# A change to a kernel

A Trainium2 kernel in Tile. Each change is traced through the code before it is run; then its result is given, and at the end why.

## The inputs

From the reference program:

~~~python
D_MODEL = 1024
BATCH = 1
SEQ = 256
DEPTH = 1
GRID_W = 64
CTX_LEN = 256
N_HEADS = 6
QK_NOPE_DIM = 128
QK_ROPE_DIM = 64
V_HEAD_DIM = 128
Q_LORA_RANK = 384
KV_LORA_RANK = 256
MLA_WIDTH = N_HEADS * V_HEAD_DIM
FOURIER_GROUPS = 4
FOURIER_GROUP_DIM = 64
FOURIER_WIDTH = FOURIER_GROUPS * FOURIER_GROUP_DIM
MIX_WIDTH = MLA_WIDTH + FOURIER_WIDTH
IN_PROJ_WIDTH = FOURIER_WIDTH + Q_LORA_RANK + KV_LORA_RANK + QK_ROPE_DIM
ROPE_BASE = 10000.0
Q_BLOCK = 128
N_EXPERTS = 32
TOP_K = 4
D_FF = 1024
SWIGLU_LIMIT = 7.0
SWIGLU_ALPHA = 1.702
EXPERT_BLOCK = 128
RMS_EPS = 1e-6
N_MOD = 6
D_A = D_MODEL // 2
GMLP_GROUPS = 4
GMLP_CHUNK = 128
D_B = D_MODEL // 2
CONV_WIDTH = 31
HEAD_DIM = 64
N_HEADS_2 = D_MODEL // 128
D_C = N_HEADS_2 * HEAD_DIM
MOBA_BLOCK = 256
MOBA_TOPK = 3
Q_CHUNK = 128
N_BRANCH = 3
D_BRANCH = 512
W_IN_COLS = 3 * D_A + 3 * D_B + 4 * D_C + N_BRANCH * D_MODEL
ALPHA = (2 * DEPTH) ** 0.25
BETA = (8 * DEPTH) ** -0.25
LN_EPS = 1e-5
DEPTH_3 = 2
N_MOD_3 = 9
def setup_inputs(seed=0):
    out = dict(first_inputs(seed))
    for name, value in second_inputs(seed + 1).items():
        if name != "x":
            out[name + "_2"] = value
    for name, value in third_inputs(seed + 2).items():
        if name != "x":
            out[name + "_3"] = value
    return out
def setup_inputs(seed=0):
    import zlib
    import numpy as np
    out = dict(_drawn_inputs(seed))
    spreads = {}
    factors = {'norm_ffn_post': 2.742,
     'norm_q_lat': 6.343,
     'b_gate': 8.0,
     'b_up': 8.0,
     'b_down': 8.0,
     'mod_b_3': 5.453,
     'norm_g_3': 3.539,
     'pool_scale_3': 6.277,
     'diff_lambda_3': 8.0,
     'diff_subln_g_3': 7.573}
    for name, (base, spread) in spreads.items():
        noise = np.random.default_rng([zlib.crc32(name.encode()), seed]).standard_normal(out[name].shape)
        drawn = base * np.exp(spread * noise) if base else spread * noise
        out[name] = jnp.asarray(drawn.astype(out[name].dtype))
    for name, factor in factors.items():
        out[name] = (out[name] * factor).astype(out[name].dtype)
    return out
~~~

## The kernel

This version passes the check below. Parts that the changes do not touch are left out, as marked.

~~~python
import math
from contextlib import ExitStack, contextmanager
import numpy as np
import concourse.bass as bass
import concourse.tile as tile
from concourse import mybir
F32 = mybir.dt.float32
F32R = mybir.dt.float32r
I32 = mybir.dt.int32
U32 = mybir.dt.uint32
AF = mybir.ActivationFunctionType
OP = mybir.AluOpType
# ... lines 13 to 15 left out
T = 256
D = 1024
KD = 8
NE = 32
# ... lines 20 to 119 left out
def emit(ctx, tc, A, out, dumps=None, upto=99):
    nc = tc.nc
    pe, act, dve, pool, sp = nc.tensor, nc.scalar, nc.vector, nc.gpsimd, nc.sync
    persist = ctx.enter_context(tc.tile_pool(name="persist", bufs=1))
    def pool_of(stack, name):
        return stack.enter_context(tc.tile_pool(name=name, bufs=1, reuse_waits="tile"))
    banks = {}
    def psum_use(stack, mm, ac, md):
        banks["pool"] = stack.enter_context(tc.tile_pool(name="psum", bufs=1, space=PSUM, reuse_waits="tile"))
# ... lines 129 to 131 left out
    def mm_tile(name="mm"):
        return bank("mm", name)
    def ac_tile(name="ac"):
        return bank("ac", name)
# ... lines 136 to 142 left out
    conA_pool_stack = ExitStack()
# ... lines 144 to 159 left out
    def router_constants():
        for n in ("sel", "strict", "iota32", "iota64"):
# ... lines 162 to 178 left out
    def token_sums(ps, k, last, ap, n):
        for i in range(n // 128):
            pe.matmul(ps[:, i:i + 1], ap[:, i * 128:(i + 1) * 128], ones[:, 0:1], start=k == 0 and i == 0,
                      stop=last, skip_group_check=True)
    def token_rows(ps, small, n):
        for i in range(n // 128):
            pe.transpose(ps[:, i * 128:(i + 1) * 128], small[:, i:i + 1].to_broadcast([128, 128]), ident)
        return ps[:, :n]
    def rms_rstd(tp, xs, dim, n, eps=eps6, sqtag=None, sqbufs=1, tile=None, keep=None):
        ps = (tile or mm_tile)("nps")
        for k, ap in enumerate(xs):
            if n == T:
                sq = persist.tile([128, n], F32, name="sq", bufs=2)
            else:
                sq = tp.tile([128, n], F32, name="sq", tag=sqtag, bufs=sqbufs)
            act.activation(sq, ap, AF.Square)
            token_sums(ps, k, k == len(xs) - 1, sq, n)
# ... lines 196 to 198 left out
        act.activation(sm[:, 0:n // 128], ps[:, :n // 128], AF.Sqrt, bias=eps, scale=1.0 / dim)
# ... lines 200 to 206 left out
    def transpose(dst, src):
        pe.transpose(dst, src, ident)
    ringA = persist_ring = ctx.enter_context(tc.tile_pool(name="ringA", bufs=1))
# ... lines 210 to 216 left out
        p, tag, bufs = ring["pat"][ring["n"] % len(ring["pat"])]
# ... lines 218 to 226 left out
    def krows(W, k0, nk):
        return W[k0 * 128:(k0 + nk) * 128, :].rearrange("(k p) n -> p k n", p=128)
    def split(dst_hi, dst_lo, src):
        act.activation(dst_hi, src, AF.Copy)
        dve.tensor_tensor(dst_lo, src, dst_hi.bitcast(F32), op=OP.subtract)
    def mm3(ps, w, xx, start, stop, **kw):
        (whi, wlo), (xhi, xlo) = w, xx
        pe.matmul(ps, whi, xhi, start=start, stop=False, **kw)
        pe.matmul(ps, whi, xlo, start=False, stop=False, **kw)
        return pe.matmul(ps, wlo, xhi, start=False, stop=stop, **kw)
    def v3(ps):
        return ps.rearrange("p (a t) -> p a t", t=T)
    class ModVec:
        def __init__(self, tp, W, c0, ng, cst, bias, dst, nvec, bank, dv=()):
# ... lines 241 to 252 left out
        def step(self):
# ... lines 254 to 258 left out
            elif self.acc is None:
# ... lines 260 to 271 left out
        def finish(self):
            rows = 32 * self.ng
            sb = persist.tile([128, 512], F32, name="modsb", tag="modsb")
            act.activation(sb[:rows], self.ps[:rows], AF.Copy)
            pt = self.bank("modpt")
            for b in range(4):
                pe.transpose(pt[:, b * rows:(b + 1) * rows], sb[:rows, b * 128:(b + 1) * 128], ident[:rows, :rows])
            v = pt[:, :4 * rows].rearrange("p (b j i) -> p j b i", b=4, i=32)
            for i in range(self.nvec):
                dve.tensor_tensor(self.dst(i).rearrange("p (j b) -> p j b", b=4), v[:, :, :, i],
                                  self.bias.rearrange("p (j b) -> p j b", b=4), op=OP.add)
    def phase1():
        with ExitStack() as st:
            p1 = pool_of(st, "p1")
            p1b = pool_of(st, "p1b")
            ssx = persist.tile([128, 2], F32, name="ssx")
            ring_use((p1b, "rawp", 1))
# ... lines 289 to 301 left out
            rs = [rms_rstd(p1, [src[:, k, :] for k in range(KD)], D, T, tile=ac_tile, keep=keep)
                  for src, keep in ((x, ssx), (xc, None))]
            rsb = p1.tile([128, 2, T], F32, name="rsb", tag="kvl")
            for i in range(2):
                act.activation(rsb[:, i], rs[i], AF.Copy)
# ... lines 307 to 319 left out
            def wsplit(src, w, name="w"):
                hl = [p1b.tile([128, 1536], F32R, name=n, tag=n, bufs=2) for n in ("whi", "wlo")]
                k, c = src.shape[1], src.shape[2]
# ... lines 323 to 326 left out
            kvps = [ac_tile("kv0"), ac_tile("kv1")]
            krps, ups = ac_tile("krp"), mm_tile("up")
            qps = [mm_tile("q0"), mm_tile("q1")]
            for c in range(4):
                for kk in range(2):
                    w = wsplit(win[c][:, kk:kk + 1, :], 1024)
                    for t in w:
                        act.activation(t[:, :, 960:], t[:, :, 896:960].bitcast(F32), AF.Copy)
                    k = 2 * c + kk
                    for s, src in ((1, xc), (0, x)):
# ... lines 337 to 339 left out
                        act.activation(hi, t, AF.Identity, bias=mod1[:, s, k:k + 1])
# ... lines 341 to 347 left out
                    mm3(krps, wc(896, 128), h2, f, l)
                    for i in range(2):
                        mm3(kvps[i], wc(640 + 128 * i, 128), h2, f, l)
                    for i in range(3):
                        mm3(qps[i // 2][:, (i % 2) * T:(i % 2) * T + T], wc(256 + 128 * i, 128), hx,
                            f and i % 2 == 0, l, skip_group_check=True)
                    for i in range(2):
                        ht = [t[:, 128 * i:128 * i + 128] for t in hx]
                        mm3(ups[:, i * T:(i + 1) * T], ht, wc(0, 256), f and i == 0, l, skip_group_check=True)
# ... lines 357 to 362 left out
            for i in range(2):
                act.activation(kvl[:, i, :], kvps[i], AF.Copy)
            for i in range(3):
                dve.tensor_copy(ql[:, i, :], qps[i // 2][:, (i % 2) * T:(i % 2) * T + T])
            dve.tensor_copy(kr, v3(krps))
            act.activation(u, v3(ups), AF.Copy)
            kvh = hl_tiles([2, 512])
            qlh = [p1.tile([128, 3, T], F32R, name=n, tag=n) for n in ("qlhi", "qllo")]
            r = rms_rstd(p1b, [kvl[:, i] for i in range(2)], 256, 512, sqtag="ysq", sqbufs=2)
# ... lines 372 to 378 left out
            def rotate(dst, src_sb):
                ps = mm_tile()
# ... lines 381 to 395 left out
            for h in range(6):
                ps = ac_tile("kn")
                for k in range(2):
                    mm3(ps, (wkv[k][0][:, 0, h * 256:h * 256 + 128], wkv[k][1][:, 0, h * 256:h * 256 + 128]),
                        (kvh[0][:, k], kvh[1][:, k]), k == 0, k == 1)
                act.activation(kn[:, h, :], ps, AF.Copy)
            for i in range(4):
                for g in range(2):
                    ps = ac_tile("v")
                    for k in range(2):
# ... lines 406 to 408 left out
                        mm3(ps[:, :384].rearrange("p (h c) -> p h c", h=3), xt, w, k == 0, k == 1)
                    if g:
                        act.activation(vv[:, i, g * 384:(g + 1) * 384], ps[:, :384], AF.Copy)
                    else:
                        dve.tensor_copy(vv[:, i, g * 384:(g + 1) * 384], ps[:, :384])
            for j in range(3):
                w = wsplit(wqr[j], 384)
                ps = mm_tile("qn")
                for i in range(2):
                    for k in range(3):
                        mm3(ps[:, i * T:(i + 1) * T], [t[:, k, 192 * i:192 * i + 128] for t in w],
                            [t[:, k, :] for t in qlh], k == 0, k == 2)
                act.activation(qn[:, 2 * j:2 * j + 2, :], v3(ps), AF.Copy, scale=sc)
                wr = [p1.tile([128, 3, 128], F32R, name=n, tag=n) for n in ("wrhi", "wrlo")]
                for t, d in zip(w, wr):
                    for i in range(2):
                        act.activation(d[:, :, 64 * i:64 * i + 64], t[:, :, 192 * i + 128:192 * i + 192].bitcast(F32),
                                       AF.Copy)
                ps = mm_tile("qr")
                for k in range(3):
                    mm3(ps[:, :T], [t[:, k, :] for t in wr], [t[:, k, :] for t in qlh], k == 0, k == 2)
                qr = p1.tile([128, T], F32, name="qr", bufs=2)
                act.activation(qr, ps[:, :T], AF.Copy, scale=sc)
# ... lines 432 to 439 left out
            mix = hl_tiles([KD, T])
            def four():
                ab = p1.tile([128, 2, 2, T], F32, name="ab", tag="kvl")
                for f in range(2):
                    ps = ac_tile("f1")
# ... lines 445 to 449 left out
                    act.activation(ab[:, f].rearrange("p v t -> p (v t)"), ps, AF.Copy)
                    ps = ac_tile("f2")
# ... lines 452 to 454 left out
                    act.activation(fr, ps[:, :T], AF.Copy)
                    ps = ac_tile("f3")
                    pe.matmul(ps[:, :T], wf[:, f, :], fr, start=True, stop=True)
                    split(mix[0][:, 6 + f, :], mix[1][:, 6 + f, :], ps[:, :T])
            def scores(h):
                b = 64 * (h % 2)
                out = []
                for i in range(2):
                    ps = mm_tile("S")
# ... lines 464 to 466 left out
                    out.append(ps)
                return out
            S = scores(0)
            for h in range(6):
                PT = p1.tile([128, 4, T], F32, name="PT", bufs=2)
                cur, S = S, scores(h + 1) if h < 5 else None
                for i in range(2):
# ... lines 474 to 477 left out
                    act.activation(P, ps, AF.Exp, bias=sm[:, 0:1], accum_out=sm[:, 2:3])
                    dve.reciprocal(sm[:, 3:4], sm[:, 2:3])
                    dve.tensor_scalar(P, P, sm[:, 3:4], None, op0=OP.mult)
                    pt = ac_tile("pt")
                    for k in range(4):
                        transpose(pt[:, k * 128:(k + 1) * 128], P[:, k * 128:(k + 1) * 128])
                    act.activation(PT[:, :, i * 128:(i + 1) * 128], pt.rearrange("p (k q) -> p k q", k=4), AF.Copy)
                ps = ac_tile("av")
                for k in range(4):
                    pe.matmul(ps[:, :T], vv[:, k, h * 128:(h + 1) * 128], PT[:, k, :], start=k == 0, stop=k == 3)
                split(mix[0][:, h, :], mix[1][:, h, :], ps[:, :T])
                if h == 0:
                    four()
            gp = vtile(8)
            dve.tensor_tensor(gp, mod1[:, 0, 16:24], V("norm_attn_post"), op=OP.mult)
            wst = persist.tile([128, KD, 3], F32, name="wst1")
            dve.memset(wst[:, :, 0], 1.0)
            dve.tensor_tensor(wst[:, :, 1], gp, gp, op=OP.mult)
            dve.tensor_copy(wst[:, :, 2], gp)
            router_constants()
            G = vtile(8)
            dve.scalar_tensor_tensor(G, mod1[:, 0, 32:40], 1.0, V("norm_ffn_pre"), op0=OP.add, op1=OP.mult)
            shift = mod1[:, 0, 24:32]
            wr = V("w_router").rearrange("p (k e) -> p k e", e=NE)
            gw, sw = [persist.tile([128, KD, NE], F32, name=n, tag="sq", bufs=2) for n in ("gw", "sw")]
            dve.tensor_tensor(sw, wr, shift[:, :, None].to_broadcast([128, KD, NE]), op=OP.mult)
            rr = persist.tile([128, 512], F32, name="rr", tag="modsb")
            rowc = rr[:, T:T + 2 * NE].rearrange("p (a e) -> p a e", a=2)
            dve.tensor_reduce(rowc[:, 0, :], sw.rearrange("p k e -> p e k"), axis=AX.X, op=OP.add)
            cps = ac_tile("rowc")
            pe.matmul(cps[:, :NE], ones, rowc[:, 0, :], start=True, stop=True)
            dve.tensor_tensor(rowc[:, 1, :], cps[:, :NE], con["b_r"], op=OP.add)
# ... lines 510 to 523 stand in the diff
                if k < KD:
                    c = 128 * (k % 2)
                    ws.append(wsplit(wor[k // 2][:, :, c:c + 128], 128))
# ... lines 527 to 556 stand in the diff
            act.activation(r, v[:, :, 0], AF.Sqrt, bias=eps6, scale=1.0 / D)
            dve.reciprocal(r, r)
            token_rows(rps[:, 0:T], r, T)
            act.activation(rr[:, :T], rps[:, :T], AF.Copy)
            dve.tensor_tensor(bb, v[:, :, 2], r, op=OP.mult)
            dve.scalar_tensor_tensor(bb, bb, 2.0, ssx, op0=OP.mult, op1=OP.add)
            dve.tensor_tensor(cc, v[:, :, 1], r, op=OP.mult)
            dve.tensor_tensor(cc, cc, r, op=OP.mult)
            dve.tensor_tensor(cc, cc, bb, op=OP.add)
            act.activation(r2, cc, AF.Sqrt, bias=eps6, scale=1.0 / D)
# ... lines 567 to 569 left out
            return wo, gp, rr, r2, gw, rowc[:, 1, :], G, shift
    wtiles = {}
    nload = [0]
    def load_upto(n):
        while nload[0] < min(n, 12 * NE):
            e, j = divmod(nload[0], 12)
            W = ("w_gate", "w_up", "w_down")[j // 4]
            wtiles.setdefault(e, [[], [], []])[j // 4].append(load(krows(A[W][e], 2 * (j % 4), 2), 2, 1024))
            nload[0] += 1
    def moe(wo, gp, rr, r2, gw, rowc, G, shift):
        with ExitStack() as st:
            ringB = pool_of(st, "ringB")
            b = [(ringB, "rawb", RB)] * RB
            ring["pat"] = ring["pat"][:NA] + b[NB:] + ring["pat"][NA:] + b[:NB]
            p = pool_of(st, "pm")
            braw = p.tile([128, 3, 512], F32, name="braw", tag="xg")
            sp.dma_start(braw, A["bexp"].rearrange("p (m n) -> p m n", n=512))
            load_upto(NSLOT)
# ... lines 588 to 611 stand in the diff
            dump("x1", x)
            def lows(n):
                for lo, pt, r, hi in pts[n:n + 2]:
# ... lines 615 to 623 stand in the diff
            lg = p.tile([128, 2, 32], F32, name="lgs")
            for i in range(2):
                dve.scalar_tensor_tensor(lg[:, i, :], lps[:, i * 32:(i + 1) * 32], r2[:, i:i + 1], rowc,
                                         op0=OP.mult, op1=OP.add)
            zero = p.tile([128, 512], F32R, name="zero", tag="g")
            pool.memset(zero.bitcast(F32), 0.0)
            m8 = p.tile([128, 2, 8], F32, name="m8")
            i8 = p.tile([128, 2, 8], U32, name="i8")
# ... lines 632 to 642 left out
            for i in range(2):
                dve.tensor_tensor(oh[:, i], con["iota32"][:, None, :].to_broadcast([128, 4, 32]),
                                  f8[:, i, 0:4, None].to_broadcast([128, 4, 32]), op=OP.is_equal)
                lsl = dve.tensor_reduce(sl[:, i, :], oh[:, i].rearrange("p j e -> p e j"), axis=AX.X, op=OP.add)
            rps = ac_tile("rk")
            pe.matmul(rps[:, 0:64], con["strict"], sl.rearrange("p i e -> p (i e)"), start=True, stop=False,
                      skip_group_check=True)
            pe.matmul(rps[:, 32:96].rearrange("p (i e) -> p i e", i=2), ones,
                      sl[:, 0:1, :].to_broadcast([128, 2, 32]), start=False, stop=False, skip_group_check=True)
            pe.matmul(rps[:, 64:96], ones, sl[:, 1, :], start=False, stop=True, skip_group_check=True)
            with tc.issue_after(lsl.ins):
# ... lines 654 to 659 left out
            def gates():
                dve.tensor_tensor(ex, m8[:, :, 0:4], m8[:, :, 0:1].to_broadcast([128, 2, 4]), op=OP.subtract)
# ... lines 662 to 664 left out
                dve.tensor_tensor(ex, ex, es[:, :, 1:2].to_broadcast([128, 2, 4]), op=OP.mult)
                for i in range(2):
                    dve.tensor_tensor(oh[:, i], oh[:, i], ex[:, i, :, None].to_broadcast([128, 4, 32]), op=OP.mult)
                    dve.tensor_reduce(wt[:, i, :], oh[:, i].rearrange("p j e -> p e j"), axis=AX.X, op=OP.add)
            acc = [ac_tile(f"acc{i}") for i in range(3)] + [md_tile("acc3")]
            for t in acc:
                pe.matmul(t, zero[:, 0:128], zero, start=True, stop=False, skip_group_check=True)
            def select(e, s0, sdst, pdst, q=""):
                for i in range(2):
                    if s0:
                        rs = p.tile([128, 1], F32, name="rs", tag="rs" + q, bufs=2)
                        dve.tensor_scalar(rs, rk[:, i, e:e + 1], float(-s0), None, op0=OP.add)
                    else:
                        rs = rk[:, i, e:e + 1]
                    if sdst is not None:
                        dve.tensor_scalar(sdst[:, i, :], con["iota64"][:, :64], rs, None, op0=OP.is_equal)
                    if pdst is not None:
# ... lines 682 to 705 stand in the diff
                    transpose(ps[:, i * 128:(i + 1) * 128], pw[:, i, :])
                act.activation(pet, ps[:, :T], AF.Copy)
            def bias_mm(ps, bs, m):
                pe.matmul(ps, bs, bhl[:, m, :], start=True, stop=False, skip_group_check=True)
            def ffn(e, xg, bs, ahead):
                ps = []
                for m in range(2):
                    t = mm_tile("gu")
                    bias_mm(t, bs, m)
                    for k in range(KD):
                        for hh in range(2):
                            pe.matmul(t[64 * hh:64 * hh + 64, :], xg[:, k, :],
# ... lines 718 to 721 left out
                    ps.append(t)
                return ps
            def swiglu(ps):
                g = p.tile([128, 512], F32, name="g")
                dve.tensor_scalar(g, ps[0], 7.0, None, op0=OP.min)
                s = p.tile([128, 512], F32, name="sg")
                act.activation(s, g, AF.Sigmoid, scale=1.702)
                dve.tensor_tensor(s, s, g, op=OP.mult)
                u = p.tile([128, 512], F32, name="uu")
# ... lines 731 to 733 left out
            def down(e, u, bs, ahead):
                pt = mm_tile("at")
                for b in range(4):
                    transpose(pt[:, b * 128:(b + 1) * 128], u[:, b * 128:(b + 1) * 128])
                at = p.tile([128, 4, 128], F32, name="at")
                act.activation(at, pt.rearrange("p (b s) -> p b s", b=4), AF.Copy)
                y = mm_tile("y")
# ... lines 741 to 749 left out
            def combine(ys, pet, r0, r1):
                for dt in range(KD):
                    pe.matmul(acc[dt // 2][:, (dt % 2) * T:(dt % 2) * T + T], ys[r0:r1, dt * 128:(dt + 1) * 128],
                              pet[r0:r1, :], start=False, stop=False, skip_group_check=True)
            def bias_sel(e, q=""):
                bs = p.tile([128, 128], F32R, name="bs", tag="bs" + q, bufs=1 if q else 2)
                dve.tensor_scalar(bs, con["sel"], float(e), None, op0=OP.is_equal)
                return bs
            def evac_y(y, ys, r0):
                act.activation(ys[r0:r0 + 64, 0:512], y[0:64, :], AF.Copy)
# ... lines 760 to 766 stand in the diff
                    ov = p.tile([128, 2048], F32, name="ov", tag="yx")
                    xg = ov[:, D:D + 512].rearrange("p (k s) -> p k s", k=KD)
                    gather(sel, 64, xg)
                    pet = ov[:, D + 512:D + 512 + T]
                    weighted(pw, pet)
                    bs = bias_sel(e, "o")
                    y = down(e, swiglu(ffn(e, xg, bs, False)), bs, False)
                    ys = ov[:, 0:D]
                    evac_y(y, ys, 0)
# ... lines 776 to 787 stand in the diff
            def weighted_pair(e):
                pw = p.tile([128, 2, 128], F32, name="Sw", tag="Sw")
                for j in range(2):
                    select(e + j, 0, None, pw[:, :, 64 * j:64 * j + 64])
# ... lines 792 to 798 stand in the diff
                cv = nc.values_load(cnt[0:1, e:e + 1], min_val=0, max_val=T)
                overflow(e, cv, 1)
                bs = bias_sel(e)
# ... lines 802 to 807 stand in the diff
                if e % 2 == 0:
                    ys = p.tile([128, D], F32, name="ys")
                    pet = weighted_pair(e)
                if e % 4 == 3 and e + 1 < NE:
                    xg = gather_batch(e // 4 + 1)
                y = down(e, u, bs, True)
                evac_y(y, ys, 64 * (e % 2))
                if e % 2:
                    pend = (ys, pet, 0, 128)
            combine(*pend)
            yx = p.tile([128, KD, T], F32, name="yx", tag="yx")
            gp = vtile(8)
            dve.tensor_tensor(gp, mod1[:, 0, 40:48], V("norm_ffn_post"), op=OP.mult)
# ... lines 821 to 824 left out
            act.activation(rs, r, AF.Copy)
            xhl = hl_tiles([KD, T])
            for k in range(KD):
                dve.scalar_tensor_tensor(yx[:, k, :], ya[k], gp[:, k:k + 1], rs, op0=OP.mult, op1=OP.mult)
# ... lines 829 to 841 left out
    class Weights:
# ... lines 843 to 848 left out
        def get(self, i):
            if i in self.ready:
                return self.ready.pop(i)
# ... lines 852 to 855 left out
            for a, b in ((0, h), (h, k)):
                whi, wlo = [self.p.tile([128, 1024], F32R, name=n, tag=n, bufs=m)[:, :h * c].rearrange(
                    "p (k n) -> p k n", n=c) for n, m in (("whi", NHI), ("wlo", NLO))]
                act.activation(whi, t[:, a:b, :], AF.Copy)
                dve.tensor_tensor(wlo, t[:, a:b, :], whi.bitcast(F32), op=OP.subtract)
                hi.append(whi)
                lo.append(wlo)
# ... lines 863 to 893 left out
    def fm_tiles(W, cis, hl, nk, evacs):
        if not isinstance(cis, (list, tuple)):
            cis, evacs = [cis], [evacs]
        ws = [W.get(ci) for ci in cis]
        pss = [mm_tile() for _ in cis]
        if len(cis) == 1:
            for j in range(2):
                for k in range(nk):
                    mm3(pss[0][:, j * T:(j + 1) * T], wcols(ws[0], k, j), pair(hl, k), k == 0, k == nk - 1)
        else:
            for k in range(nk):
                for w, ps in zip(ws, pss):
                    for j in range(2):
                        mm3(ps[:, j * T:(j + 1) * T], wcols(w, k, j), pair(hl, k), k == 0 and j == 0, k == nk - 1,
                            skip_group_check=True)
        for ps, evac in zip(pss, evacs):
# ... lines 910 to 914 left out
    def tm_mm(w, hl, nk, evac):
        ps = mm_tile()
# ... lines 917 to 924 left out
    def v3(ps):
        return ps.rearrange("p (a t) -> p a t", t=T)
    def ln_stats(tp, tiles, dim, eps, n=T):
        ps = mm_tile("lnm")
# ... lines 929 to 931 left out
        act.activation(sm[:, 0:n // 128], ps[:, :n // 128], AF.Copy, scale=1.0 / dim)
# ... lines 933 to 935 left out
        return rms_rstd(tp, tiles, dim, n, eps=eps)
    def phase2(xhl):
        with ExitStack() as st:
            p = pool_of(st, "p2")
            w2, wb, wo2 = A["w_in_2"], A["w_branch_2"], A["w_out_2"]
            order = {}
            specs = []
            def add(key, ap, k, c):
                order[key] = len(specs)
                specs.append((ap, k, c))
# ... lines 946 to 957 left out
            W = Weights(pw, specs)
# ... lines 959 to 975 left out
            def cp(dst, i, **kw):
                return lambda ps: act.activation(dst[:, 2 * i:2 * i + 2, :], v3(ps), AF.Copy, **kw)
            def cpt(dst, i):
                return lambda ps: act.activation(dst[:, :, 256 * i:256 * i + 256], v3(ps), AF.Copy)
            def fn(dst, i, f):
                return lambda ps: act.activation(dst[:, 2 * i:2 * i + 2, :], v3(ps), f)
# ... lines 982 to 988 left out
            fm_tiles(W, [order["c_q", i] for i in range(2)], xhl, 8, [cp(cq, i, scale=0.125) for i in range(2)])
            for i in range(2):
                fm_tiles(W, order["c_k", i], xhl, 8, cp(ck, i))
            for i in range(2):
                tm_tiles(W, order["c_v", i], xhl, 8, cpt(cv, i))
            att = t4("att")
            dist = cb["dist"].rearrange("p (i k) -> p i k", i=2)
            def attention():
                for j in range(4):
                    aps = ac_tile("attn")
                    PTs = []
                    for hh in range(2):
# ... lines 1001 to 1004 left out
                        pt = ac_tile("pt")
                        ps = ac_tile("S")
                        sm = p.tile([128, 2, 4], F32, name="sm2", bufs=2)
                        for i in range(2):
# ... lines 1009 to 1015 left out
                            act.activation(P[:, :nk], P[:, :nk], AF.Exp, bias=sm[:, i, 0:1], accum_out=sm[:, i, 1:2])
                            dve.reciprocal(sm[:, i, 2:3], sm[:, i, 1:2])
                            dve.tensor_scalar(P[:, :nk], P[:, :nk], sm[:, i, 2:3], None, op0=OP.mult)
                            for k in range(i + 1):
                                transpose(pt[:, k * T + i * 128:k * T + i * 128 + 128], P[:, k * 128:(k + 1) * 128])
                        act.activation(PT[:, 0, :], pt[:, 0:T], AF.Copy)
                        act.activation(PT[:, 1, 128:], pt[:, T + 128:], AF.Copy)
                        PTs.append(PT)
# ... lines 1024 to 1031 left out
                    act.activation(att[:, j, :], aps[:, :T], AF.Copy)
            attn = attention()
            side.append(attn)
# ... lines 1035 to 1037 left out
            for i in range(2):
                fm_tiles(W, order["b_val", i], xhl, 8, cp(bval, i))
            for i in range(2):
                def ev(ps, i=i):
                    g = p.tile([128, 2, T], F32, name="gtmp", bufs=1)
                    act.activation(g, v3(ps), AF.Sigmoid)
                    dve.tensor_tensor(glu[:, 2 * i:2 * i + 2, 30:], g, bval[:, 2 * i:2 * i + 2, :], op=OP.mult)
                fm_tiles(W, order["b_glu", i], xhl, 8, ev)
# ... lines 1046 to 1057 left out
            for i in range(2):
                tm_tiles(W, order["a_v", i], xhl, 8, cpt(av, i))
            cvn = conv()
            side.append(cvn)
            mod0 = mod3_steps(p, [(0, 0)], ())
            side.append(mod0)
            au, bg, cg = t4("au"), t4("bg"), t4("cg")
            for i in range(2):
                fm_tiles(W, order["a_u", i], xhl, 8, cp(au, i))
            for i in range(2):
                def ev(ps, i=i):
                    g = p.tile([128, 2, T], F32, name="gtmp", bufs=1)
                    act.activation(g, v3(ps), AF.Silu)
                    pool.tensor_tensor(au[:, 2 * i:2 * i + 2, :], g, au[:, 2 * i:2 * i + 2, :], op=OP.mult)
                fm_tiles(W, order["a_g", i], xhl, 8, ev)
# ... lines 1073 to 1077 left out
            act.activation(mv[:, :, 2:3], mv[:, :, 1:2], AF.Sqrt, bias=eps5)
# ... lines 1079 to 1084 left out
            for n, dst in (("b_g", bg), ("c_g", cg)):
                for i in range(2):
                    fm_tiles(W, order[n, i], xhl, 8, fn(dst, i, AF.Silu))
            ya = ys_tiles(0)
            for g in range(4):
                ps = ac_tile("z")
# ... lines 1091 to 1094 left out
                dve.tensor_tensor(z, ps[:, :T].rearrange("p (i t) -> p i t", i=2),
                                  rows["sg_b_2"][:, None, g * 128:(g + 1) * 128].to_broadcast([128, 2, 128]), op=OP.add)
# ... lines 1097 to 1100 left out
            def merge_branch(n):
                for c in range(2):
                    gm = p.tile([128, 4, T], F32, name="gm", tag="gm")
                    for i in range(2):
                        fm_tiles(W, order["m", n, 2 * c + i], xhl, 8, fn(gm, i, AF.Sigmoid))
                    yield
                    w = W.get(order["br", n, c])
                    for jj in range(2):
                        ps = mm_tile()
                        for j2 in range(2):
                            for k in range(4):
                                mm3(ps[:, j2 * T:(j2 + 1) * T], wcols(w, k, 2 * jj + j2), pair(yhl[n], k), k == 0, k == 3)
                        o = slice(4 * c + 2 * jj, 4 * c + 2 * jj + 2)
                        gj = gm[:, 2 * jj:2 * jj + 2, :]
                        if n == 0:
                            dve.tensor_tensor(mixed[:, o, :], v3(ps), gj, op=OP.mult)
                        else:
                            dve.tensor_tensor(gj, v3(ps), gj, op=OP.mult)
# ... lines 1119 to 1133 left out
            for k in range(4):
                dve.scalar_tensor_tensor(cacc[:, k, :], cacc[:, k, :], V("cv_ln_g_2", k, 1), r,
                                         op0=OP.mult, op1=OP.mult)
                act.activation(cacc[:, k, :], cacc[:, k, :], AF.Silu, bias=V("cv_ln_b_2", k, 1))
# ... lines 1138 to 1148 left out
            wst = p.tile([128, KD, 4], F32, name="wst")
            dve.memset(wst[:, :, 0], 1.0)
            dve.tensor_tensor(wst[:, :, 1], g, g, op=OP.mult)
            dve.tensor_tensor(wst[:, :, 2], g, b, op=OP.mult)
            dve.tensor_tensor(wst[:, :, 3], b, b, op=OP.mult)
            cps = md_tile("lnc")
            for k in range(KD):
                pe.matmul(cps[:, 0:4], ones, wst[:, k, :], start=k == 0, stop=k == KD - 1)
# ... lines 1157 to 1159 left out
            G = vtile(8)
            dve.scalar_tensor_tensor(G, mod3[:, 0, 8:16], 1.0, V("norm_g_3", 0, 8), op0=OP.add, op1=OP.mult)
            sh = mod3[:, 0, 0:8]
            hps, sps = ac_tile("lns0"), ac_tile("lns")
            v = sps[:, 0:16].rearrange("p (i c) -> p i c", i=2)
            first = [True]
            def shifted(i, srow):
                c = slice(2 * i, 2 * i + 2)
                dve.tensor_tensor(x[:, c, :], x[:, c, :], srow[:, None, :].to_broadcast([128, 2, T]), op=OP.subtract)
                sq = p.tile([128, 2, T], F32, name="lnsq", tag="gtmp", bufs=1)
                act.activation(sq, x[:, c, :], AF.Square)
                for k in range(2):
                    for j in range(2):
                        t = slice(128 * j, 128 * j + 128)
                        for src, o, n in ((x[:, 2 * i + k, t], 0, 3), (sq[:, k, t], 4, 2)):
                            pe.matmul(v[:, j, o:o + n], src, wst[:, 2 * i + k, 0:n], start=first[0],
# ... lines 1176 to 1178 left out
            for i in range(4):
                w = W.get(order["o", i])
                ps = mm_tile()
                for j in range(2):
                    for k in range(KD):
                        mm3(ps[:, j * T:(j + 1) * T], wcols(w, k, j), pair(mhl, k), k == 0, k == KD - 1)
# ... lines 1185 to 1229 left out
    def phase3(hhl):
        with ExitStack() as st:
# ... lines 1232 to 1255 left out
            W = Weights(pw, specs)
# ... lines 1257 to 1259 left out
            last = {}
# ... lines 1261 to 1266 left out
            class Norm:
# ... lines 1268 to 1271 left out
                def add(self, j, ps):
# ... lines 1273 to 1276 left out
                    self.sq[j] = p.tile([128, 2 * T], F32, name="sq2", bufs=4)
# ... lines 1278 to 1287 left out
            def modulate(i, s, norm):
                G = vtile(8)
# ... lines 1290 to 1368 left out
                        ps = ac_tile("pm")
# ... lines 1370 to 1377 left out
            def diff_mix(norm):
# ... lines 1379 to 1394 left out
                sg = p.tile([128, 1], F32, name="sgl")
# ... lines 1396 to 1400 left out
                def head(h):
# ... lines 1402 to 1415 left out
                    pt = ac_tile("pt")
# ... lines 1417 to 1561 left out
~~~

## The check

Each version is built for the chip and then run in the instruction-level simulator with its race detector on. The run must end, and the outputs must be finite and agree with the reference within bounds. A version can fail by a data race, a semaphore race, a deadlock, NaN or inf, wrong values, a read of memory that it has not written, or a refusal by the build. The simulator fills memory that was never written with NaN and refuses most reads of bytes that still belong to an earlier tile. Tile gives a tile its slot at its first write; tiles of one tag take their slots in the order in which the code first writes them, while other ready work may be reordered; a deadlock over slots is found when the kernel is built.

## Change 1, to the kernel above

~~~diff
--- before.py
+++ after.py
@@ -510,14 +510,22 @@
             dve.tensor_tensor(gw, wr, G[:, :, None].to_broadcast([128, KD, NE]), op=OP.mult)
             sps = ac_tile("wos")
             v = sps[:, 0:8].rearrange("p (i c) -> p i c", i=2)
-            wo, sqs, xys = [], [], []
-            def stats(j):
-                for k in (2 * j, 2 * j + 1):
+            wo, parts = [], []
+            def part(k0, n, ps):
+                sq = p1b.tile([128, 512], F32, name="ysq", bufs=2)[:, :n * T]
+                xy = p1b.tile([128, 2, T], F32, name="xy", bufs=2)[:, :n]
+                act.activation(sq, ps, AF.Square)
+                dve.tensor_tensor(xy, x[:, k0:k0 + n, :], v3(ps), op=OP.mult)
+                parts.append((k0, n, sq, xy))
+            def stats():
+                k0, n, sq, xy = parts.pop(0)
+                for j in range(n):
+                    k = k0 + j
                     for i in range(2):
                         c = slice(i * 128, i * 128 + 128)
-                        pe.matmul(v[:, i, 0:2], sqs[j][:, T * (k % 2):T * (k % 2) + T][:, c], wst[:, k, 0:2],
+                        pe.matmul(v[:, i, 0:2], sq[:, j * T:(j + 1) * T][:, c], wst[:, k, 0:2],
                                   start=k == 0 and i == 0, stop=k == KD - 1, skip_group_check=True)
-                        pe.matmul(v[:, i, 2:3], xys[j][:, k % 2, c], wst[:, k, 2:3], start=False, stop=k == KD - 1,
+                        pe.matmul(v[:, i, 2:3], xy[:, j, c], wst[:, k, 2:3], start=False, stop=k == KD - 1,
                                   skip_group_check=True)
             ws = []
             def wo_split(k):
@@ -527,30 +535,29 @@
             wo_split(0)
             wo_split(1)
             preload(AF.Sqrt)
-            for j in range(4):
-                ps = mm_tile("wo")
-                for jj in range(2):
-                    k0 = 2 * j + jj
-                    o = ps[:, jj * T:(jj + 1) * T]
-                    w = ws.pop(0)
-                    with ExitStack() as order:
-                        if k0:
-                            order.enter_context(tc.issue_after(last.ins))
-                        for k in range(KD):
-                            last = mm3(o, [t[:, k, :] for t in w], [t[:, k, :] for t in mix], k == 0, k == KD - 1)
-                    if not jj:
-                        wo_split(k0 + 2)
-                        if j:
-                            stats(j - 1)
-                sq = p1b.tile([128, 512], F32, name="ysq", bufs=2)
-                xy = p1b.tile([128, 2, T], F32, name="xy", bufs=2)
-                act.activation(sq, ps, AF.Square)
-                dve.tensor_tensor(xy, x[:, 2 * j:2 * j + 2, :], v3(ps), op=OP.mult)
-                wo_split(2 * j + 3)
-                sqs.append(sq)
-                xys.append(xy)
-                wo.append(ps)
-            stats(3)
+            for k0 in range(KD):
+                if k0 == KD - 1:
+                    o = ac_tile("wo7")[:, :T]
+                elif k0 % 2:
+                    o = ps[:, T:]
+                else:
+                    ps = mm_tile("wo")
+                    o = ps[:, :T]
+                w = ws.pop(0)
+                with ExitStack() as order:
+                    if k0:
+                        order.enter_context(tc.issue_after(last.ins))
+                    for k in range(KD):
+                        last = mm3(o, [t[:, k, :] for t in w], [t[:, k, :] for t in mix], k == 0, k == KD - 1)
+                if parts:
+                    stats()
+                if k0 >= KD - 2:
+                    part(k0, 1, o)
+                elif k0 % 2:
+                    part(k0 - 1, 2, ps)
+                wo_split(k0 + 2)
+                wo.append(o)
+            stats()
             t = persist.tile([128, 2, 6], F32, name="wot")
             r, r2, bb, cc = (t[:, :, i] for i in range(4))
             rps = ac_tile("wor")
@@ -588,24 +595,27 @@
             hhi, hlo = hl_tiles([2, D])
             bhl = p.tile([128, 3, 512], F32R, name="bhl")
             bhi = p.tile([128, 3, 512], F32R, name="bhi", tag="yx")
+            act.activation(bhi, braw, AF.Copy)
+            act.activation(bhl[0:64], braw[0:64], AF.Copy)
             lps = ac_tile("lg")
             pts = []
             for k in range(KD):
-                y = p.tile([128, T], F32, name="y1", tag=("sg", "uu")[k % 2])
-                ly = dve.scalar_tensor_tensor(y, wo[k // 2][:, (k % 2) * T:(k % 2) * T + T], gp[:, k:k + 1], rr[:, :T],
+                y = p.tile([128, T], F32, name="y1", **(dict(tag=("sg", "uu")[k % 2]) if k % 4 < 2 else dict(tag="pet", bufs=2)))
+                ly = dve.scalar_tensor_tensor(y, wo[k], gp[:, k:k + 1], rr[:, :T],
                                               op0=OP.mult, op1=OP.mult)
                 if k in (3, 6, 7):
                     ly = dve.tensor_tensor(x[:, k, :], x[:, k, :], y, op=OP.add)
                 else:
                     lx = pool.tensor_tensor(x[:, k, :], x[:, k, :], y, op=OP.add)
                 for i in range(2):
-                    pe.matmul(lps[:, i * 32:(i + 1) * 32], x[:, k, i * 128:(i + 1) * 128], gw[:, k, :],
+                    lm = pe.matmul(lps[:, i * 32:(i + 1) * 32], x[:, k, i * 128:(i + 1) * 128], gw[:, k, :],
                               start=k == 0 and i == 0, stop=k == KD - 1, skip_group_check=True)
                 if k % 4 == 3:
                     for i in range(2):
                         pt = mm_tile("ht")
-                        for j in range(4):
-                            transpose(pt[:, j * 128:(j + 1) * 128], x[:, k - 3 + j, i * 128:(i + 1) * 128])
+                        with tc.issue_after(lm.ins):
+                            for j in range(4):
+                                transpose(pt[:, j * 128:(j + 1) * 128], x[:, k - 3 + j, i * 128:(i + 1) * 128])
                         c = slice(128 * (k - 3), 128 * (k + 1))
                         lh = act.activation(hhi[:, i, c], pt, AF.Copy, scale=r2[:, i:i + 1])
                         pts.append((hlo[:, i, c], pt, r2[:, i:i + 1], hhi[:, i, c].bitcast(F32)))
@@ -615,9 +625,6 @@
                     dve.scalar_tensor_tensor(lo, pt, r, hi, op0=OP.mult, op1=OP.subtract)
             with tc.issue_after(ly.ins):
                 lows(0)
-            with tc.issue_after(lh.ins):
-                act.activation(bhi, braw, AF.Copy)
-                act.activation(bhl[0:64], braw[0:64], AF.Copy)
             with tc.issue_after(lx.ins):
                 pool.tensor_tensor(bhl[64:128], braw[64:128], bhi[64:128].bitcast(F32), op=OP.subtract)
             preload(AF.Exp)
@@ -682,24 +689,33 @@
                         n = pdst.shape[2]
                         dve.tensor_scalar(pdst[:, i, :], con["iota64"][:, :n], rs, wt[:, i, e:e + 1],
                                           op0=OP.is_equal, op1=OP.mult)
+            def gather_mm(o, d, sel):
+                j = 0
+                for i in range(2):
+                    for part in (hhi, hlo):
+                        pe.matmul(o, part[:, i, d * 128:(d + 1) * 128], sel[:, i, :], start=j == 0, stop=j == 3)
+                        j += 1
+            def gather_out(xg, v, d0, m, on_act):
+                if m > 2:
+                    n = v.shape[2]
+                    for f, op in ((G, OP.mult), (shift, OP.add)):
+                        dve.tensor_tensor(xg, v, f[:, d0:d0 + m, None].to_broadcast([128, m, n]), op=op)
+                        v = xg
+                    return
+                for d in range(m):
+                    g, c = [f[:, d0 + d:d0 + d + 1] for f in (G, shift)]
+                    if on_act:
+                        act.activation(xg[:, d, :], v[:, d, :], AF.Identity, bias=c, scale=g)
+                    else:
+                        dve.tensor_scalar(xg[:, d, :], v[:, d, :], g, c, op0=OP.mult, op1=OP.add)
             def gather(sel, n, xg):
                 m = 512 // n
                 for d0 in range(0, KD, m):
                     ps = mm_tile("xg")
-                    for d in range(m):
-                        j = 0
-                        for i in range(2):
-                            for part in (hhi, hlo):
-                                pe.matmul(ps[:, d * n:(d + 1) * n], part[:, i, (d0 + d) * 128:(d0 + d + 1) * 128],
-                                          sel[:, i, :], start=j == 0, stop=j == 3)
-                                j += 1
                     v = ps.rearrange("p (d s) -> p d s", s=n)
                     for d in range(m):
-                        o, k = xg[:, d0 + d, :], d0 + d
-                        if d0 // m % 2:
-                            act.activation(o, v[:, d, :], AF.Identity, bias=shift[:, k:k + 1], scale=G[:, k:k + 1])
-                        else:
-                            dve.tensor_scalar(o, v[:, d, :], G[:, k:k + 1], shift[:, k:k + 1], op0=OP.mult, op1=OP.add)
+                        gather_mm(v[:, d, :], d0 + d, sel)
+                    gather_out(xg[:, d0:d0 + m, :], v, d0, m, d0 // m % 2)
             def weighted(pw, pet):
                 ps = mm_tile("pwt")
                 for i in range(2):
@@ -760,7 +776,7 @@
                 dve.tensor_copy(ys[r0:r0 + 64, 512:], y[64:128, :])
             def overflow(e, cv, blk):
                 with tc.If(cv > CAP * blk, preferred_fallthrough_block=False):
-                    sel = p.tile([128, 2, 64], F32R, name="So", tag="S")
+                    sel = p.tile([128, 2, 64], F32R, name="So")
                     pw = p.tile([128, 2, 128], F32, name="Swo", tag="Sw")
                     dve.memset(pw, 0.0)
                     select(e, CAP * blk, sel, pw[:, :, :64], "o")
@@ -776,12 +792,27 @@
                     combine(ys, pet, 0, 64)
                     if blk < 3:
                         overflow(e, cv, blk + 1)
-            def gather_batch(b):
+            def gather_first():
                 sel = p.tile([128, 2, 256], F32R, name="S", tag="S")
+                choose(sel, 0)
+                xg = p.tile([128, KD, 256], F32, name="xg", tag="xg")
+                gather(sel[:, :, :64], 64, xg[:, :, :64])
+                return sel, xg
+            def gather_rest(sel, xg):
+                for d0 in range(0, KD, 2):
+                    ps = mm_tile("xg")
+                    v = ps[:, :384].rearrange("p (d s) -> p d s", s=192)
+                    for d in range(2):
+                        gather_mm(v[:, d, :], d0 + d, sel[:, :, 64:])
+                    gather_out(xg[:, d0:d0 + 2, 64:], v, d0, 2, d0 // 2 % 2)
+            def choose(sel, b):
                 for i in range(2):
                     dve.tensor_tensor(sel[:, i].rearrange("p (j s) -> p j s", j=4),
                                       con["iota64"][:, None, :64].to_broadcast([128, 4, 64]),
                                       rk[:, i, 4 * b:4 * b + 4, None].to_broadcast([128, 4, 64]), op=OP.is_equal)
+            def gather_batch(b):
+                sel = p.tile([128, 2, 256], F32R, name="S", tag="S")
+                choose(sel, b)
                 xg = p.tile([128, KD, 256], F32, name="xg", tag="xg")
                 gather(sel, 256, xg)
                 return xg
@@ -792,7 +823,7 @@
                 pet = p.tile([128, T], F32, name="pet", tag="pet", bufs=2)
                 weighted(pw, pet)
                 return pet
-            xg = gather_batch(0)
+            sel, xg = gather_first()
             gates()
             pend = None
             for e in range(NE):
@@ -802,6 +833,8 @@
                 j = 64 * (e % 4)
                 ps = ffn(e, xg[:, :, j:j + 64], bs, True)
                 u = swiglu(ps)
+                if not e:
+                    gather_rest(sel, xg)
                 if pend:
                     combine(*pend)
                     pend = None
~~~

### Trace

1. The hunks in order.
   - Hunk 1: the stats code becomes `part(k0, n, ps)` and a queue `parts`. Tags `ysq` and `xy` (two slots each) and PSUM tile `sps` are touched.
   - Hunk 2: the output projection runs as eight trips. k0=0..6 use mm banks and k0=7 uses `ac_tile("wo7")`; `wo` now has eight entries.
   - Hunk 3: the `bhi`/`bhl` copies move earlier, `y1` takes tags `sg`/`uu`/`pet`, `wo[k]` replaces the slice, and the transposes follow `lm`.
   - Hunk 4: the block under `issue_after(lh.ins)` goes.
   - Hunk 5: `gather_mm` and `gather_out` are factored out, with a broadcast DVE form for m > 2.
   - Hunk 6: the overflow `sel` gets its own tag `So`.
   - Hunk 7: `gather_first`, `gather_rest` and `choose` appear.
   - Hunks 8 and 9: they are called before the loop and after `swiglu` of expert 0.

2. Is every stats column fed exactly once, in order? At k0=1 `part(0, 2, ps)` is queued. At k0=2 `if parts: stats()` pops k=0,1. At k0=3 `parts` is empty, then (2,2) is queued; k0=4 pops it; k0=5 queues (4,2); k0=6 pops it and queues (6,1); k0=7 pops 6 and queues (7,1); the trailing `stats()` pops 7. `start=k == 0 and i == 0` fires once, first in the bank, and `stop` falls on k=7. Later columns find their bits clear and overwrite, as the Trainium skill's PSUM page describes for groups sharing a bank on disjoint columns. All eight are covered.

3. Can the two `ysq`/`xy` slots jam? Five parts use slots 0,1,0,1,0. The third is first written after k0=5, and its slot's reader was emitted at k0=2. The fourth, at k0=6, needs part (2,2), read at k0=4. The fifth, at k0=7, needs (4,2), read at k0=6. Each reader precedes the next writer in the code, so no wait points forward.

4. Shapes for n=1: `sq` is `[:, :256]`, `o` is [128,256], `v3(o)` is [128,1,256], `xy[:, :1]` is [128,1,256], and x is `[:, 6:7, :]`. In `stats`, `sq[:, 0:256][:, c]` and `xy[:, 0, c]` match. DVE takes one PSUM input, `v3(ps)`. These operands are legal.

5. Does the half bank of the fourth mm tile matter? k0=6 writes `ps[:, :T]` and nothing writes `ps[:, T:]`. Its readers are `part(6, 1, o)` and `wo[6]`, both limited to the first half. For k0=1,3,5 the second half is written with its own `start` after the first half's group has ended, and clearing bits leaves the data in place. No unwritten column is read.

6. Is there an ac bank for `wo7`? It lives from k0=7 until y of k=7 in `moe`. Overlapping it are `wos` (until the rstd arithmetic), `wor` (until the copy into `rr`) and then `lg`. The `psum_use` arguments are left out, but `kvps` plus `krps` keep three ac tiles open together, and `acc` takes three more together, so at least three exist. `rowc` is last read by the `b_r` add, before `wos`. At most three of `wos`, `wo7`, `wor` are live; `lg` takes a slot that `wos` or `wor` leaves. `rk` and `acc` come after y of k=7. The count fits.

7. Weight splits: `wo_split(0)` and `wo_split(1)` come first, then `wo_split(k0 + 2)` after the matmuls of k0. Two `whi`/`wlo` slots hold k0 and k0+1, and k0+2 reuses what k0 has just read. At k0=6 and 7, `if k < KD` skips. `last` is set before it is used, since k0=0 skips the context.

8. The moved copies: `act.activation(bhi, braw, AF.Copy)` now stands before the y loop. `braw` is filled by the `sp.dma_start` above it, and Tile makes the copy wait. Could the wait close a circle? The DMA can only need bytes of earlier phases, whose accessors are already emitted. `bhi` is the first `yx` tile printed in this pool. `bhl[64:128]` reads `bhi[64:128]` later on Pool, under `issue_after(lx.ins)`; `lx` is still set at k=0,1,2,4,5. Removing the `lh` edge drops only ordering, not a data dependency.

9. `y1` tags: k=0 `sg`, 1 `uu`, 2 and 3 `pet`, 4 `sg`, 5 `uu`, 6 and 7 `pet`. The `pet` tile is [128, T] with bufs=2, the same as later. At k=6 the slot is k=2's or k=3's, whose readers are the Pool add of k=2 and the DVE add of k=3. Real `pet` tiles are written after the loop. Pool touches only SBUF here (`x`, `y`), while the PSUM read of `wo[k]` stays on DVE.

10. `issue_after(lm.ins)`: at k=3 and 7 it places the transposes behind the logits matmul of the same k. That matmul needs `x[:, k]` and `gw`, neither of which depends on the transposes. There is no cycle.

11. The `ht` banks: two tiles at k=3 can take the mm banks of wo tiles 0 and 1, read by k=0..3; two more at k=7 take those of tiles 2 and 3, read by k=4..6. Those releases precede.

12. `gather_out` with m=8: `v` is [128,8,64], the broadcast G is [128,8,64], and the output is `xg[:, 0:8, :]`. The first pass has one PSUM input; the second, `v = xg`, adds `shift` in place from SBUF. The values equal the former fused scale and add. For n=256, m=2 and the per-d path is the old one.

13. Is `xg` complete before each read? `gather_first` chooses all 256 columns of `sel` and writes `xg[:, :, 0:64]`. Expert 0's ffn reads j=0, columns 0:64. After `swiglu`, `gather_rest` runs d0=0,2,4,6: `ps[:, :384]` gives two groups of 192 columns, both within one bank, with moving operand `sel[:, i, 64:]` of 192 columns. It writes `xg[:, d0:d0+2, 64:]` for all eight d. Expert 1 reads columns 64:128 later in code order, so Tile supplies the read-after-write wait. Each bank is evacuated by one engine, ACT or DVE, so two readers never meet in it.

14. With S live across the overflow of e=0, would the old tag have jammed? The overflow stands before `ffn` and `gather_rest`, so a second S tile would wait on a reader emitted after it. The diff gives it `name="So"` with its own slot, which removes that wait. A nested `So` at blk+1 comes after the outer one's last gather. At e=3, `gather_batch(1)` needs S and `xg` free: `gather_rest` and `ffn(3)` precede it.

15. The new tag costs 2·64·4 = 512 bytes per partition. The pool total cannot be formed from the printed lines. The mm tiles of `gather_rest` follow the reads of both `gu` banks within `swiglu`, and `down` comes next, so no slot is held forward.

16. Forecast: no step leads to a failure. The riskiest new access is expert 0 running while columns 64:256 of `xg` are unwritten and `S` is still held. It is closed by `if not e: gather_rest(sel, xg)` ahead of expert 1's ffn, and by `name="So"` for the overflow. What remains is the unseen space total and the unseen `psum_use` counts. A pass is expected.

Verdict before the run: it passes the check (chance of passing: 88 in 100).

### Result

The version passed the check.

## Why change 1 passed

A near version deadlocked:

~~~text
DeadlockException: Deadlock detected!
Tile bs_3320 (needed by I-3321, InstTensorScalarPtr from kernel.py::772) is waiting for a slot of tag 'bs' (without tag= or offset=, a tile's tag is its name) of pool 'pm' (bufs=2); all of that tag's slots are held by bs_2245, bs_2810.
Tile So_1847 (needed by I-1846, BassTileConditionalBlock from kernel.py::778) is waiting for a slot of tag 'S' of pool 'pm' (bufs=1); all of that tag's slots are held by S_1784.
[cut]
~~~

From that version to this one:

~~~diff
--- before.py
+++ after.py
@@ -777,5 +777,5 @@
             def overflow(e, cv, blk):
                 with tc.If(cv > CAP * blk, preferred_fallthrough_block=False):
-                    sel = p.tile([128, 2, 64], F32R, name="So", tag="S")
+                    sel = p.tile([128, 2, 64], F32R, name="So")
                     pw = p.tile([128, 2, 128], F32, name="Swo", tag="Sw")
                     dve.memset(pw, 0.0)
~~~

The easiest place to break was the life of the selection tile `S`, whose tag has one slot (bufs=1 in the message). Before the change, `gather_batch(0)` read all of `S` ahead of the expert loop, so an overflow tile on the same tag found the slot free. The change makes `sel, xg = gather_first()` gather only the first 64 columns. The last readers of `S` are now in `gather_rest(sel, xg)`, which stands after `overflow(e, cv, 1)` for expert 0.

The line that holds is `sel = p.tile([128, 2, 64], F32R, name="So")`: with no `tag=`, the tag is the name, as the message says, so `So` has its own slot. The near version differs only there, with `tag="S"`. Its message shows `So_1847`, needed by the conditional block I-1846, waiting for tag 'S', held by `S_1784`. That slot is released only after the matmuls of `gather_rest`. Likely these cannot run ahead because their `mm` tiles come after the overflow's in code order. The wait on `bs_3320` is likely a consequence: both `bs` slots are held by tiles of blocked work.

The rule comes from the code and the message: a one-slot tag must not be first written again, in code order, before its holder's last reader when that reader cannot be moved ahead.

On a chip. No chip run of this version is shown, and a pass in the simulator leaves that open.

The trace in hindsight. The forecast was right. Step 14 decided it: it placed the overflow before `gather_rest` and named `name="So"` as the line that removes the wait; the near version's message confirms that wait on tag 'S'.

One detail of step 15 is false: for expert 0 `down` does not come next after `gather_rest`, since `pet = weighted_pair(e)` stands between them and takes an `mm` tile through `mm_tile("pwt")`. That tile is read by the copy into `pet` before `down`, so the step's conclusion stands. Recounted: the five `parts` pops, the slot reuse, the `pet` tags at k=2, 3, 6, 7 and the 512 bytes of `So` all hold.

Step 6 inferred the number of ac banks and step 11 assumed the rotation of the mm banks, since the `psum_use` arguments are left out. Step 15 rested on left-out lines of `swiglu` for the read of the second `gu` bank. The pass settles the doubts over SBUF space and PSUM slots for the build, and the run's values.

To carry over. When a change moves the last read of a tile on a one-slot tag to a later place, check every tile of that tag first written in between, conditional blocks included: when that read cannot be moved ahead, give each its own tag or place it after that read.
